# A change to a kernel

A Trainium2 kernel in raw Bass for eight cores. Each change is traced through the code before it is run; then its result is given, and at the end why.

## The inputs

From the reference program:

~~~python
D_MODEL = 1024
BATCH = 4
SEQ = 4096
DEPTH = 1
CTX_LEN = 256
GRID_W = 64
HEAD_DIM = 128
N_HEADS_GDN = 4
N_HEADS_RET = 4
W_GDN = N_HEADS_GDN * HEAD_DIM
W_RET = N_HEADS_RET * HEAD_DIM
MIX_WIDTH = W_GDN + W_RET
IN_COLS = 4 * W_GDN + 4 * N_HEADS_GDN + 4 * W_RET
CONV_K = 5
CHUNK = 64
D_FF = ((8 * D_MODEL + 3 * 256 - 1) // (3 * 256)) * 256
ROPE_THETA = 10000.0
ROPE_SEQ_PAIRS = 16
ROPE_ROW_PAIRS = 24
ROPE_COL_PAIRS = 24
HALF = HEAD_DIM // 2
NORM_EPS = 1e-6
def setup_inputs(seed: int = 0) -> dict:
    key = jax.random.key(seed)
    ks = jax.random.split(key, 19)
    f32 = jnp.float32
    def nrm(k, shape, scale):
        return scale * jax.random.normal(k, shape, f32)
    x = nrm(ks[0], (BATCH, SEQ, D_MODEL), 1.0)
    c = nrm(ks[1], (BATCH, D_MODEL), 1.0)
    ctx = nrm(ks[2], (BATCH, CTX_LEN, D_MODEL), 1.0)
    c_ctx = nrm(ks[3], (D_MODEL,), 1.0)
    ada_w = nrm(ks[4], (DEPTH, D_MODEL, 6 * D_MODEL), D_MODEL ** -0.5)
    ada_b = nrm(ks[5], (DEPTH, 6 * D_MODEL), 0.02)
    norm_mix_g = 1.0 + nrm(ks[6], (DEPTH, D_MODEL), 0.05)
    norm_ffn_g = 1.0 + nrm(ks[7], (DEPTH, D_MODEL), 0.05)
    w_in = nrm(ks[8], (DEPTH, D_MODEL, IN_COLS), D_MODEL ** -0.5)
    conv_w = nrm(ks[9], (DEPTH, CONV_K, 3 * W_GDN), CONV_K ** -0.5)
    gdn_a_log = jnp.log(jax.random.uniform(ks[10], (DEPTH, 2, N_HEADS_GDN), f32, 1.0, 16.0))
    dt = jnp.exp(jax.random.uniform(ks[11], (DEPTH, 2, N_HEADS_GDN), f32, math.log(1e-3), math.log(1e-1)))
    gdn_dt_bias = dt + jnp.log(-jnp.expm1(-dt))
    gdn_norm_g = 1.0 + nrm(ks[12], (DEPTH, HEAD_DIM), 0.05)
    heads = jnp.arange(N_HEADS_RET, dtype=f32)
    ret_decay_logit = jnp.log(2.0 ** (5.0 + heads) - 1.0) + nrm(ks[13], (DEPTH, 2, N_HEADS_RET), 0.01)
    ret_norm_g = 1.0 + nrm(ks[14], (DEPTH, HEAD_DIM), 0.05)
    w_out = nrm(ks[15], (DEPTH, MIX_WIDTH, D_MODEL), MIX_WIDTH ** -0.5)
    w_ffn_in = nrm(ks[16], (DEPTH, D_MODEL, 2 * D_FF), D_MODEL ** -0.5)
    w_ffn_out = nrm(ks[17], (DEPTH, D_FF, D_MODEL), D_FF ** -0.5)
    final_g = 1.0 + nrm(ks[18], (D_MODEL,), 0.05)
    return {"x": x, "c": c, "ctx": ctx, "c_ctx": c_ctx, "ada_w": ada_w, "ada_b": ada_b,
            "norm_mix_g": norm_mix_g, "norm_ffn_g": norm_ffn_g, "w_in": w_in, "conv_w": conv_w,
            "gdn_a_log": gdn_a_log, "gdn_dt_bias": gdn_dt_bias, "gdn_norm_g": gdn_norm_g,
            "ret_decay_logit": ret_decay_logit, "ret_norm_g": ret_norm_g, "w_out": w_out,
            "w_ffn_in": w_ffn_in, "w_ffn_out": w_ffn_out, "final_g": final_g}
~~~

## The kernel

This version passes the check below. Parts that the changes do not touch are left out, as marked.

~~~python
import contextlib
import numpy as np
import concourse.bass as bass
import concourse.mybir as mybir
from concourse.bass_utils import run_bass_kernel_spmd
F32 = mybir.dt.float32
BF16 = mybir.dt.bfloat16
U8 = mybir.dt.uint8
AF = mybir.ActivationFunctionType
ALU = mybir.AluOpType
CTX, LAT, DM, HD, C = 256, 4096, 1024, 128, 128
T = CTX + LAT
NCH = T // C
OWN0, OWN1 = 2, 18
NOWN = 16
DFF = 2816
EPS = 1e-6
QS = float(HD) ** -0.5
CB_I, CB_MI, CB_MS, CB_LM, CB_DIST, CB_ONES, NCB = 0, 1, 3, 5, 19, 21, 22
RO_GN, RO_RN, RO_AL, RO_DTB, RO_RL, NRS = 0, 128, 256, 264, 272, 280
RO_FG, RO_B1, RO_B2, NRO = 280, 1304, 2328, 3352
class Signal:
    counting = True
    def __init__(self, sem):
        self.sem = sem
        self.n = 0
        self.value = {}
    def up(self, *keys, by=1):
        self.n += by
        if Signal.counting:
            for k in keys:
                self.value[k] = self.n
        return self.sem, by
    def dma(self, *keys):
        return self.up(*keys, by=16)
    def at(self, *key):
        k = key[0] if len(key) == 1 else key
        if Signal.counting:
            return self.sem, 1
        return self.sem, self.value[k]
class Nothing:
    def then_inc(self, sem, by):
        return self
class Engine:
    def __init__(self, real):
        self.real = real
        self.had = {}
    def wait_ge(self, sem, value):
        if self.real is None or self.had.get(sem.num, 0) >= value:
            return
        self.had[sem.num] = value
        self.real.wait_ge(sem, value)
    def matmul(self, out, lhsT, rhs, start=True, stop=True):
        return self.real.matmul(out, lhsT, rhs, start=start, stop=stop) if self.real else Nothing()
    def transpose(self, out, in_, ident):
        return self.real.transpose(out, in_, ident) if self.real else Nothing()
    def activation(self, out, in_, func, **kw):
        return self.real.activation(out, in_, func, **kw) if self.real else Nothing()
    def copy(self, out, in_):
        return self.real.copy(out, in_) if self.real else Nothing()
    def tensor_copy(self, out, in_):
        return self.real.tensor_copy(out, in_) if self.real else Nothing()
    def tensor_tensor(self, out, a, b, op):
        return self.real.tensor_tensor(out, a, b, op) if self.real else Nothing()
    def tensor_scalar(self, out, a, s1, s2, op0, op1=None):
        if not self.real:
            return Nothing()
        if op1 is None:
            return self.real.tensor_scalar(out, a, s1, None, op0)
        return self.real.tensor_scalar(out, a, s1, s2, op0, op1)
    def scalar_tensor_tensor(self, out, a, s, b, op0, op1):
        return self.real.scalar_tensor_tensor(out, a, s, b, op0, op1) if self.real else Nothing()
    def copy_predicated(self, out, mask, data):
        return self.real.copy_predicated(out, mask, data) if self.real else Nothing()
    def memset(self, out, v):
        return self.real.memset(out, v) if self.real else Nothing()
    def dma_start(self, out, in_):
        return self.real.dma_start(out=out, in_=in_) if self.real else Nothing()
    def drain(self):
        return self.real.drain() if self.real else Nothing()
def interleave(gens):
    gens = list(gens)
    while gens:
        nxt = []
        for g in gens:
            try:
                yield next(g)
                nxt.append(g)
            except StopIteration:
                pass
        gens = nxt
def chain(gs):
    for g in gs:
        yield from g
def delayed(g, n):
    for _ in range(n):
        yield None
    yield from g
def prep_steps(g):
    for k in ("kp", "dec", "nA", "init"):
        yield (k, g, 0)
    for l in range(2, 8):
        yield ("X", g, l)
        yield ("ED", g, l)
def scan_steps(g, j):
    yield ("pk", g, j)
    yield ("pv", g, j)
    if g["full"]:
        yield ("pq", g, j)
    yield ("S", g, j)
def gdn_groups():
    fg = [(0, c0, [0, 1]) for c0 in [0] + list(range(OWN0, OWN1, 2))]
    rg = [(1, c0, [1, 0]) for c0 in [0] + list(range(NCH - 2, OWN0 - 1, -2))]
    out = []
    i = k = 0
    while i < len(fg) or k < len(rg):
        if k < len(rg):
            out.append(rg[k]); k += 1
        if i < len(fg) and k * len(fg) >= i * len(rg):
            out.append(fg[i]); i += 1
    last = {}
    groups = []
    for n, (d, c0, order) in enumerate(out):
        groups.append(dict(n=n, d=d, c0=c0, order=order, t=n % 4, s=n % 8, full=OWN0 <= c0 < OWN1))
    for g in groups:
        g["before"] = []
        for j in g["order"]:
            g["before"].append(last.get(g["d"]))
            last[g["d"]] = g["c0"] + j
    return groups
def gdn_schedule(groups):
    out = []
    prev = []
    for w0 in range(0, len(groups) + 4, 4):
        wave = groups[w0:w0 + 4]
        gens = [delayed(prep_steps(g), i) for i, g in enumerate(wave)]
        for d in range(2):
            sc = [scan_steps(g, j) for g in prev if g["d"] == d for j in range(2)]
            if sc:
                gens.append(chain(sc))
        out += [s for s in interleave(gens) if s is not None]
        prev = wave
    return out
def ret_schedule():
    def step(d, c):
        if OWN0 <= c < OWN1:
            yield ("qk", d, c)
        yield ("S", d, c)
    def batch():
        yield ("kz", 1, 0)
        yield ("batch", 1, 0)
# ... lines 152 to 154 left out
def build():
    nc = bass.Bass("TRN2", target_bir_lowering=False)
    def IN(name, shape):
        return nc.dram_tensor(name, list(shape), F32, kind="ExternalInput").ap()
# ... lines 159 to 164 left out
    out = nc.dram_tensor("out", [2048, DM], F32, kind="ExternalOutput").ap()
    adv = ada_w.rearrange("(k p) n -> p k n", p=128)
    wv = w_in.rearrange("(k p) n -> p k n", p=128)
    wov = w_out.rearrange("(k p) n -> p k n", p=128)
    wfov = w_fo.rearrange("(k p) n -> p k n", p=128)
    wfiv = w_fi.rearrange("(k p) n -> p k n", p=128)
    top = contextlib.ExitStack()
    def sig(name):
        return Signal(top.enter_context(nc.semaphore(name)))
    def SB(stack, name, shape, dt):
        return stack.enter_context(nc.sbuf_tensor(name, list(shape), dt))
    with top:
        banks = [top.enter_context(nc.psum_tensor("bank%d" % i, [128, 512], F32)) for i in range(8)]
        def bank16(i):
            return banks[i][:, :].bitcast(BF16)
# ... lines 180 to 184 left out
        idb = SB(top, "idb", [128, 128], BF16)
        def cb(i):
            i = i - 14 if i >= CB_DIST else i
            return cstf[:, i * 128:(i + 1) * 128]
        ones_f = cb(CB_ONES)
        MI = [cb(CB_MI), cb(CB_MI + 1)]; MS = [cb(CB_MS), cb(CB_MS + 1)]; DIST = [cb(CB_DIST), cb(CB_DIST + 1)]
        def LM8(d, l):
            return lm8[:, d * 7 + (l - 1), :, :]
        modT = SB(top, "modT", [128, 48, 2], F32)
        g1row = SB(top, "g1row", [128, DM], BF16); g2row = SB(top, "g2row", [128, DM], BF16)
        sc1 = SB(top, "sc1", [128, 8, 4], F32)
        sc2 = SB(top, "sc2", [128, 8, 2], F32)
# ... lines 197 to 206 left out
        yT = SB(top, "yT", [128, 8, 2048], BF16)
# ... lines 208 to 235 left out
        W_ = 256
        def bfv(base, k):
            return base[:, k * W_:(k + 1) * W_].rearrange("p (g x) -> p g x", x=128)
        def f32v(base, k):
            return base[:, k * W_:(k + 2) * W_].bitcast(F32).rearrange("p (g x) -> p g x", x=128)
# ... lines 241 to 267 left out
        wo = SB(top, "wo", [128, 8, DM], BF16)
        fgrow = SB(top, "fgrow", [128, DM], F32)
        wfo = SB(top, "wfo", [128, 22, DM], BF16)
        wst = [SB(top, "wst%d" % i, [128, 8, 512], BF16) for i in range(2)]
        x1 = SB(top, "x1", [128, 4, DM], F32)
        h2T = SB(top, "h2T", [128, 8, 512], BF16)
        aT = SB(top, "aT", [128, 22, 512], BF16)
        xob = [SB(top, "xob%d" % i, [128, DM], F32) for i in range(2)]
        fsq = [SB(top, "fsq%d" % i, [128, DM], BF16) for i in range(2)]
        fss = [SB(top, "fss%d" % i, [128, 4], F32) for i in range(2)]
        fxn = [SB(top, "fxn%d" % i, [128, DM], BF16) for i in range(2)]
        sg = [SB(top, "sg%d" % i, [128, 4, 512], BF16) for i in range(2)]
        ob = [SB(top, "ob%d" % i, [128, DM], F32) for i in range(2)]
        d_cst = sig("d_cst"); d_lmf = sig("d_lmf"); const = sig("const"); stage = sig("stage")
        d_cv = sig("d_cv"); d_bias = sig("d_bias"); d_adw = [sig("d_adw%d" % i) for i in range(2)]
        scv_ok = sig("scv_ok"); scb_ok = sig("scb_ok"); ada = sig("ada"); grow = sig("grow"); mod = sig("mod")
        d_xt = [sig("d_xt%d" % i) for i in range(2)]
# ... lines 285 to 298 left out
        d_row = sig("d_row"); d_ob = [sig("d_ob%d" % i) for i in range(2)]; wo_dve = sig("wo_dve"); wo_pool = sig("wo_pool")
        d_xo = [sig("d_xo%d" % i) for i in range(2)]; x1p = sig("x1p"); x1_ok = sig("x1_ok"); f_rstd = sig("f_rstd"); f_xn = sig("f_xn")
        f_tr = sig("f_tr"); f_ha = sig("f_ha"); f_hd = sig("f_hd"); d_wst = [sig("d_wst%d" % i) for i in range(2)]
        ffp = sig("ffp"); f_sg = sig("f_sg"); f_aT = sig("f_aT"); wfo_ok = sig("wfo_ok"); fop = sig("fop"); x2 = sig("x2")
        o_rstd = sig("o_rstd"); o_ok = sig("o_ok"); d_out = [sig("d_out%d" % i) for i in range(2)]
# ... lines 304 to 310 left out
        def bc(ap2d, n=2):
            return ap2d.unsqueeze(1).to_broadcast([128, n, 128])
        def fl(ap):
            return ap.rearrange("p g x -> p (g x)")
        def end_of(e, k):
            e.drain().then_inc(*stage.up((k, e.real is None)))
            e.wait_ge(stage.sem, 4 * k)
        def sp_program(sp):
# ... lines 319 to 338 left out
            sp.wait_ge(stage.sem, 4 * 3)
            sp.dma_start(fgrow[:], rowc[:, RO_FG:RO_FG + DM]).then_inc(*d_row.dma("fg"))
            for k in range(8):
                if k >= 2:
                    sp.wait_ge(*(wo_dve if k % 2 else wo_pool).at(k - 2))
                sp.dma_start(ob[k % 2][:], wov[:, k, :]).then_inc(*d_ob[k % 2].dma(("wo", k)))
            for grp in range(4):
                for bb in range(4):
                    blk = grp * 4 + bb
                    if blk >= 2:
                        sp.wait_ge(*x1_ok.at(blk - 2, 1))
                    sp.dma_start(xob[blk % 2][:], xo[blk * 128:(blk + 1) * 128, :]).then_inc(*d_xo[blk % 2].dma(blk))
                if grp == 0:
                    for j in range(22):
                        if j >= 2:
                            sp.wait_ge(*wfo_ok.at(j - 2))
                        else:
                            sp.wait_ge(*(wo_dve if j else wo_pool).at(6 + j))
                        sp.dma_start(ob[j % 2][:], wfov[:, j, :]).then_inc(*d_ob[j % 2].dma(("wfo", j)))
                for bb in range(4):
                    blk = grp * 4 + bb
                    sp.wait_ge(*o_ok.at(blk))
                    sp.dma_start(out[blk * 128:(blk + 1) * 128, :], ob[blk % 2][:]).then_inc(*d_out[blk % 2].dma(blk))
            sp.wait_ge(*d_out[0].at(14))
            sp.wait_ge(*d_out[1].at(15))
        def pe_program(pe):
            pe.wait_ge(*scv_ok.at("scv"))
# ... lines 366 to 535 left out
        def pe_ret(pe, h):
# ... lines 537 to 609 left out
            for oc in own:
                pe.wait_ge(*on_pool.at(h, oc))
                if oc >= 2:
                    pe.wait_ge(*y_ok.at(h, oc - 2))
                pe.transpose(bank16(6 + oc % 2)[:, 0:128], ysc[oc % 2][:], idb[:]).then_inc(*on_pe.up((h, oc)))
            pe.wait_ge(*y_ok.at(h, 15))
        def pe_ffn(pe):
            pe.wait_ge(*wo_dve.at(7))
            pe.wait_ge(*wo_pool.at(6))
            nst = 0
            for grp in range(4):
                for bb in range(4):
                    blk = grp * 4 + bb
                    for hf in range(2):
                        if blk >= 1:
                            pe.wait_ge(*x1_ok.at(blk - 1, hf))
                        if grp >= 1:
                            pe.wait_ge(*x2.at(blk - 1 if bb == 0 else grp * 4 - 1, 1))
                        for k in range(8):
                            m = pe.matmul(banks[hf][:, :], yT[:, k, blk * 128:(blk + 1) * 128], wo[:, k, hf * 512:(hf + 1) * 512], k == 0, k == 7)
                        m.then_inc(*x1p.up((blk, hf)))
                    pe.wait_ge(*f_xn.at(blk))
                    if blk >= 1:
                        pe.wait_ge(*f_ha.at(blk - 1))
                        pe.wait_ge(*f_hd.at(blk - 1))
                    for k in range(8):
                        m = pe.transpose(bank16(2 + k // 4)[:, (k % 4) * 128:(k % 4 + 1) * 128], fxn[blk % 2][:, k * 128:(k + 1) * 128], idb[:])
                    m.then_inc(*f_tr.up(blk))
                pe.wait_ge(*f_ha.at(grp * 4 + 3))
                pe.wait_ge(*f_hd.at(grp * 4 + 3))
                for j0 in range(0, 22, 4):
                    nj = min(4, 22 - j0)
                    pe.wait_ge(*d_wst[nst % 2].at(nst))
                    for jj in range(nj):
                        j = j0 + jj
                        if j >= 2:
                            pe.wait_ge(*f_sg.at(grp, j - 2))
                        elif grp >= 1:
                            pe.wait_ge(*f_sg.at(grp - 1, 20 + j))
                        for k in range(8):
                            m = pe.matmul(banks[4 + j % 2][:, :], wst[nst % 2][:, k, jj * 128:(jj + 1) * 128], h2T[:, k, :], k == 0, k == 7)
                        m.then_inc(*ffp.up((grp, "g", j), ("wst", nst)))
                    nst += 1
                    pe.wait_ge(*d_wst[nst % 2].at(nst))
                    for jj in range(nj):
                        j = j0 + jj
                        if j >= 2:
                            pe.wait_ge(*f_aT.at(grp, j - 2))
                        elif grp >= 1:
                            pe.wait_ge(*f_aT.at(grp - 1, 20 + j))
                        for k in range(8):
                            m = pe.matmul(banks[6 + j % 2][:, :], wst[nst % 2][:, k, jj * 128:(jj + 1) * 128], h2T[:, k, :], k == 0, k == 7)
                        m.then_inc(*ffp.up((grp, "u", j), ("wst", nst)))
                    nst += 1
                pe.wait_ge(*f_aT.at(grp, 21))
                pe.wait_ge(*wfo_ok.at(21))
                for bb in range(4):
                    blk = grp * 4 + bb
                    for hf in range(2):
                        if bb >= 1:
                            pe.wait_ge(*x2.at(blk - 1, hf))
                        for j in range(22):
                            m = pe.matmul(banks[hf][:, :], aT[:, j, bb * 128:(bb + 1) * 128], wfo[:, j, hf * 512:(hf + 1) * 512], j == 0, j == 21)
                        m.then_inc(*fop.up((blk, hf)))
        def act_program(act):
            act.wait_ge(*d_cv.at("cv"))
# ... lines 676 to 807 left out
        def act_ret(act, h):
# ... lines 809 to 863 left out
            for oc in own:
                act.wait_ge(*on_pe.at(h, oc))
                act.copy(yT[:, h, oc * 128:(oc + 1) * 128], bank16(6 + oc % 2)[:, 0:128]).then_inc(*y_ok.up((h, oc)))
        def act_ffn(act):
            for grp in range(4):
                for bb in range(4):
                    blk = grp * 4 + bb
                    i = blk % 2
                    act.wait_ge(*x1_ok.at(blk, 1))
                    if blk >= 2:
                        act.wait_ge(*f_xn.at(blk - 2))
                    if grp >= 1:
                        act.wait_ge(*o_ok.at(grp * 4 - 1))
                    act.activation(fsq[i][:], x1[:, bb, :], AF.Square, accum_out=fss[i][:, 0:1]).then_inc(*f_rstd.up(("sq", blk)))
                    act.wait_ge(*f_rstd.at("sq", blk))
                    act.activation(fss[i][:, 1:2], fss[i][:, 0:1], AF.Ln, bias=EPS, scale=1.0 / DM).then_inc(*f_rstd.up(("ln", blk)))
                    act.wait_ge(*f_rstd.at("ln", blk))
                    act.activation(fss[i][:, 2:3], fss[i][:, 1:2], AF.Exp, scale=-0.5).then_inc(*f_rstd.up(("rs", blk)))
                    act.wait_ge(*f_tr.at(blk))
                    for k in range(4):
                        m = act.activation(h2T[:, k, bb * 128:(bb + 1) * 128], bank16(2)[:, k * 128:(k + 1) * 128], AF.Identity,
                                           bias=sc2[:, k, 1:2], scale=sc2[:, k, 0:1])
                    m.then_inc(*f_ha.up(blk))
                for j in range(22):
                    act.wait_ge(*ffp.at(grp, "g", j))
                    if j >= 8:
                        act.wait_ge(*f_aT.at(grp, j - 8))
                    act.activation(sg[(j // 4) % 2][:, j % 4, :], banks[4 + j % 2][:, :], AF.Silu).then_inc(*f_sg.up((grp, j)))
                for bb in range(4):
                    blk = grp * 4 + bb
                    i = blk % 2
                    act.wait_ge(*x2.at(blk, 1))
                    if blk >= 2:
                        act.wait_ge(*o_ok.at(blk - 2))
                    act.activation(fsq[i][:], x1[:, bb, :], AF.Square, accum_out=fss[i][:, 0:1]).then_inc(*o_rstd.up(("sq", blk)))
                    act.wait_ge(*o_rstd.at("sq", blk))
                    act.activation(fss[i][:, 1:2], fss[i][:, 0:1], AF.Ln, bias=EPS, scale=1.0 / DM).then_inc(*o_rstd.up(("ln", blk)))
                    act.wait_ge(*o_rstd.at("ln", blk))
                    act.activation(fss[i][:, 2:3], fss[i][:, 1:2], AF.Exp, scale=-0.5).then_inc(*o_rstd.up(("rs", blk)))
        def dve_program(dve):
# ... lines 904 to 907 left out
            dve.tensor_copy(idb[:], cstf[:, 0:128]).then_inc(*const.up("idb"))
# ... lines 909 to 923 left out
            dve.tensor_copy(sc2[:, :, 1], modT[:, 24:32, 0]).then_inc(*mod.up("sc2"))
# ... lines 925 to 1058 left out
        def dve_rope(dve, i, bank, c0, G):
            pv3 = bank[:, 0:G * 128].rearrange("p (g x) -> p g x", x=128)
            t1 = pv3[:, :, 0:64]; t2 = pv3[:, :, 64:128]
            cosv = cs_sb[:, c0:c0 + G, 0:64]; sinv = cs_sb[:, c0:c0 + G, 64:128]
            dve.tensor_tensor(rts[i][:, 0, 0:G, :], t1, cosv, ALU.mult)
            dve.tensor_tensor(rts[i][:, 1, 0:G, :], t2, sinv, ALU.mult)
            dve.tensor_tensor(rts[i][:, 2, 0:G, :], t1, sinv, ALU.mult)
            return dve.tensor_tensor(rts[i][:, 3, 0:G, :], t2, cosv, ALU.mult)
# ... lines 1067 to 1134 left out
        def dve_ffn(dve):
            for k in range(1, 8, 2):
                dve.wait_ge(*d_ob[1].at("wo", k))
                dve.tensor_tensor(wo[:, k, :], ob[1][:], g1row[:], ALU.mult).then_inc(*wo_dve.up(k))
            for grp in range(4):
                for bb in range(4):
                    blk = grp * 4 + bb
                    i = blk % 2
                    dve.wait_ge(*d_xo[i].at(blk))
                    if grp >= 1:
                        dve.wait_ge(*o_ok.at(grp * 4 - 1))
                    for hf in range(2):
                        dve.wait_ge(*x1p.at(blk, hf))
                        dve.tensor_tensor(x1[:, bb, hf * 512:(hf + 1) * 512], banks[hf][:, :], xob[i][:, hf * 512:(hf + 1) * 512], ALU.add).then_inc(*x1_ok.up((blk, hf)))
                    dve.wait_ge(*f_rstd.at("rs", blk))
                    if blk >= 2:
                        dve.wait_ge(*f_tr.at(blk - 2))
                    dve.tensor_scalar(fxn[i][:], x1[:, bb, :], fss[i][:, 2:3], None, ALU.mult).then_inc(*f_xn.up(blk))
                    dve.wait_ge(*f_tr.at(blk))
                    for k in range(4, 8):
                        m = dve.tensor_scalar(h2T[:, k, bb * 128:(bb + 1) * 128], bank16(3)[:, (k - 4) * 128:(k - 3) * 128],
                                              sc2[:, k, 0:1], sc2[:, k, 1:2], ALU.mult, ALU.add)
                    m.then_inc(*f_hd.up(blk))
                for j in range(22):
                    dve.wait_ge(*ffp.at(grp, "u", j))
                    dve.wait_ge(*f_sg.at(grp, j))
                    if grp >= 1:
                        dve.wait_ge(*fop.at(grp * 4 - 1, 1))
                    dve.tensor_tensor(aT[:, j, :], banks[6 + j % 2][:, :], sg[(j // 4) % 2][:, j % 4, :], ALU.mult).then_inc(*f_aT.up((grp, j)))
                    if grp == 0:
                        dve.wait_ge(*d_ob[j % 2].at("wfo", j))
                        dve.tensor_tensor(wfo[:, j, :], ob[j % 2][:], g2row[:], ALU.mult).then_inc(*wfo_ok.up(j))
                for bb in range(4):
                    blk = grp * 4 + bb
                    i = blk % 2
                    for hf in range(2):
                        dve.wait_ge(*fop.at(blk, hf))
                        dve.wait_ge(*f_xn.at(grp * 4 + 3))
                        dve.tensor_tensor(x1[:, bb, hf * 512:(hf + 1) * 512], banks[hf][:, :], x1[:, bb, hf * 512:(hf + 1) * 512], ALU.add).then_inc(*x2.up((blk, hf)))
                    dve.wait_ge(*o_rstd.at("rs", blk))
                    if blk >= 2:
                        dve.wait_ge(*d_out[i].at(blk - 2))
                    else:
                        dve.wait_ge(*wfo_ok.at(21))
                    dve.wait_ge(*d_row.at("fg"))
                    dve.scalar_tensor_tensor(ob[i][:], x1[:, bb, :], fss[i][:, 2:3], fgrow[:], ALU.mult, ALU.mult).then_inc(*o_ok.up(blk))
        def pool_program(pool):
            end_of(pool, 1)
            pool.dma_start(wab[:], w_ab.rearrange("(k p) n -> p k n", p=128)).then_inc(*d_wab.dma("wab"))
            for h in range(4):
                for w, col in (("k", 512 + h * 128), ("v", 1024 + h * 128), ("q", h * 128), ("z", 1536 + h * 128)):
                    if w == "k" and h > 0:
                        pool.wait_ge(*zp.at(h - 1, 15))
                    elif w == "v":
                        pool.wait_ge(*proj.at(h, "k", 8))
                    elif w == "q":
                        pool.wait_ge(*proj.at(h, "v", 8))
                    elif w == "z":
                        pool.wait_ge(*proj.at(h, "q", 4))
                    pool.dma_start(wq[:], wv[:, :, col:col + 128]).then_inc(*d_wq.dma((h, w)))
                pool.wait_ge(*q_ok.at(h))
                if h > 0:
                    pool.wait_ge(*y_ok.at(h - 1, 15))
                for d in range(2):
                    pool.memset(Sf[d][:], 0.0)
                    pool.memset(Sb[d][:], 0.0)
                pool.memset(oacc[:], 0.0).then_inc(*zero.up(h))
                pool.wait_ge(*zero.at(h))
                pool_waves(pool, h)
                for oc in own:
                    pool.wait_ge(*on_dve.at(h, oc))
                    if oc >= 2:
                        pool.wait_ge(*on_pe.at(h, oc - 2))
                    else:
                        pool.wait_ge(*z_ok.at(h, 15))
                    pool.tensor_tensor(ysc[oc % 2][:], junk[:, 128 + (oc % 2) * 128:256 + (oc % 2) * 128], zs[:, oc, :], ALU.mult).then_inc(*on_pool.up((h, oc)))
            end_of(pool, 2)
            for c0, G in kgroups:
                m = pool.dma_start(cs_sb[:, c0:c0 + G, :], cs[:, c0:c0 + G, :])
                m.then_inc(*d_cs.dma("all"))
            for h in range(4, 8):
                pool_ret(pool, h)
            end_of(pool, 3)
            pool_ffn(pool)
# ... lines 1219 to 1251 left out
        def pool_first(h, c):
            return order_of[c] == 0
# ... lines 1254 to 1307 left out
        def pool_ffn(pool):
            for k in range(0, 8, 2):
                pool.wait_ge(*d_ob[0].at("wo", k))
                pool.tensor_tensor(wo[:, k, :], ob[0][:], g1row[:], ALU.mult).then_inc(*wo_pool.up(k))
            nst = 0
            for grp in range(4):
                for j0 in range(0, 22, 4):
                    nj = min(4, 22 - j0)
                    for half in range(2):
                        if nst >= 2:
                            pool.wait_ge(*ffp.at("wst", nst - 2))
                        pool.dma_start(wst[nst % 2][:, :, 0:nj * 128], wfiv[:, :, half * DFF + j0 * 128:half * DFF + (j0 + nj) * 128]).then_inc(*d_wst[nst % 2].dma(nst))
                        nst += 1
        programs = dict(sync=sp_program, tensor=pe_program, scalar=act_program, vector=dve_program, gpsimd=pool_program)
        signals = [s for s in locals().values() if isinstance(s, Signal)]
        signals += [s for ring in (d_adw, d_xt, d_rw, d_ob, d_xo, d_wst, d_out) for s in ring]
# ... lines 1324 to 1336 left out
def _flipseq(a):
    return np.concatenate([a[:CTX][::-1], a[CTX:][::-1]], axis=0)
def _rope_tables():
    rows = LAT // 64
    row = np.repeat(np.arange(rows, dtype=np.float32), 64)
    col = np.tile(np.arange(64, dtype=np.float32), rows)
# ... lines 1343 to 1345 left out
    def aa(pos, n):
        inv = (np.float32(10000.0) ** (-np.arange(n, dtype=np.float32) / np.float32(n))).astype(np.float32)
        return pos[:, None] * inv[None, :]
# ... lines 1349 to 1450 left out
~~~

## The check

Each version is built for the chip and then run in the instruction-level simulator with its race detector on. The run must end, and the outputs must be finite and agree with the reference within bounds. A version can fail by a data race, a semaphore race, a deadlock, NaN or inf, wrong values, a read of memory that it has not written, or a refusal by the build. The simulator fills memory that was never written with NaN and refuses most reads of bytes that still belong to an earlier tile.

## Change 1, to the kernel above

~~~diff
--- before.py
+++ after.py
@@ -268,16 +268,16 @@
         wo = SB(top, "wo", [128, 8, DM], BF16)
         fgrow = SB(top, "fgrow", [128, DM], F32)
         wfo = SB(top, "wfo", [128, 22, DM], BF16)
-        wst = [SB(top, "wst%d" % i, [128, 8, 512], BF16) for i in range(2)]
-        x1 = SB(top, "x1", [128, 4, DM], F32)
-        h2T = SB(top, "h2T", [128, 8, 512], BF16)
+        wst = [SB(top, "wst%d" % i, [128, 8, 2, 256], BF16) for i in range(3)]
+        x1 = [SB(top, "x1%d" % i, [128, 4, DM], F32) for i in range(2)]
         aT = SB(top, "aT", [128, 22, 512], BF16)
-        xob = [SB(top, "xob%d" % i, [128, DM], F32) for i in range(2)]
-        fsq = [SB(top, "fsq%d" % i, [128, DM], BF16) for i in range(2)]
-        fss = [SB(top, "fss%d" % i, [128, 4], F32) for i in range(2)]
+        fsq = SB(top, "fsq", [128, DM], BF16)
+        fss = [SB(top, "fss%d" % i, [128, 4], F32) for i in range(2)]; oss2 = [SB(top, "oss2%d" % i, [128, 4], F32) for i in range(2)]
         fxn = [SB(top, "fxn%d" % i, [128, DM], BF16) for i in range(2)]
-        sg = [SB(top, "sg%d" % i, [128, 4, 512], BF16) for i in range(2)]
+        sg = [SB(top, "sg%d" % i, [128, 512], BF16) for i in range(3)]
         ob = [SB(top, "ob%d" % i, [128, DM], F32) for i in range(2)]
+        wstage = [x1[1][:, i, :] for i in range(3)]
+        wstage += [aT[:, 4 * i:4 * i + 4, :].rearrange("p a x -> p (a x)").bitcast(F32) for i in range(5)]
         d_cst = sig("d_cst"); d_lmf = sig("d_lmf"); const = sig("const"); stage = sig("stage")
         d_cv = sig("d_cv"); d_bias = sig("d_bias"); d_adw = [sig("d_adw%d" % i) for i in range(2)]
         scv_ok = sig("scv_ok"); scb_ok = sig("scb_ok"); ada = sig("ada"); grow = sig("grow"); mod = sig("mod")
@@ -296,10 +296,10 @@
         r_k = sig("r_k"); r_v = sig("r_v"); r_q = sig("r_q"); r_z = sig("r_z"); r_rot = sig("r_rot"); r_kt = sig("r_kt"); r_qt = sig("r_qt")
         r_ktp = sig("r_ktp"); r_qtp = sig("r_qtp"); r_kT = sig("r_kT"); r_vt = sig("r_vt"); r_qT = sig("r_qT"); r_zs = sig("r_zs")
         rc_act = sig("rc_act"); rc_dve = sig("rc_dve"); kz = sig("kz"); kzp = sig("kzp")
-        d_row = sig("d_row"); d_ob = [sig("d_ob%d" % i) for i in range(2)]; wo_dve = sig("wo_dve"); wo_pool = sig("wo_pool")
-        d_xo = [sig("d_xo%d" % i) for i in range(2)]; x1p = sig("x1p"); x1_ok = sig("x1_ok"); f_rstd = sig("f_rstd"); f_xn = sig("f_xn")
-        f_tr = sig("f_tr"); f_ha = sig("f_ha"); f_hd = sig("f_hd"); d_wst = [sig("d_wst%d" % i) for i in range(2)]
-        ffp = sig("ffp"); f_sg = sig("f_sg"); f_aT = sig("f_aT"); wfo_ok = sig("wfo_ok"); fop = sig("fop"); x2 = sig("x2")
+        d_row = sig("d_row"); d_wo = [sig("d_wo%d" % i) for i in range(8)]; d_ob = [sig("d_ob%d" % i) for i in range(2)]; wo_dve = sig("wo_dve"); wo_pool = sig("wo_pool")
+        d_x1 = [sig("d_x1%d" % i) for i in range(4)]; x1p = sig("x1p"); x1_ok = sig("x1_ok"); f_rstd = sig("f_rstd"); f_xn = sig("f_xn")
+        f_tr = sig("f_tr"); f_ha = sig("f_ha"); f_hd = sig("f_hd"); d_wst = [sig("d_wst%d" % i) for i in range(3)]
+        ffg = sig("ffg"); ffu = sig("ffu"); f_sg = sig("f_sg"); f_aT = sig("f_aT"); wfo_ok = sig("wfo_ok"); fop = sig("fop"); x2 = sig("x2")
         o_rstd = sig("o_rstd"); o_ok = sig("o_ok"); d_out = [sig("d_out%d" % i) for i in range(2)]
         groups = gdn_groups()
         waves = gdn_schedule(groups)
@@ -339,26 +339,23 @@
             sp.wait_ge(stage.sem, 4 * 3)
             sp.dma_start(fgrow[:], rowc[:, RO_FG:RO_FG + DM]).then_inc(*d_row.dma("fg"))
             for k in range(8):
-                if k >= 2:
-                    sp.wait_ge(*(wo_dve if k % 2 else wo_pool).at(k - 2))
-                sp.dma_start(ob[k % 2][:], wov[:, k, :]).then_inc(*d_ob[k % 2].dma(("wo", k)))
-            for grp in range(4):
-                for bb in range(4):
-                    blk = grp * 4 + bb
-                    if blk >= 2:
-                        sp.wait_ge(*x1_ok.at(blk - 2, 1))
-                    sp.dma_start(xob[blk % 2][:], xo[blk * 128:(blk + 1) * 128, :]).then_inc(*d_xo[blk % 2].dma(blk))
-                if grp == 0:
-                    for j in range(22):
-                        if j >= 2:
-                            sp.wait_ge(*wfo_ok.at(j - 2))
-                        else:
-                            sp.wait_ge(*(wo_dve if j else wo_pool).at(6 + j))
-                        sp.dma_start(ob[j % 2][:], wfov[:, j, :]).then_inc(*d_ob[j % 2].dma(("wfo", j)))
-                for bb in range(4):
-                    blk = grp * 4 + bb
-                    sp.wait_ge(*o_ok.at(blk))
-                    sp.dma_start(out[blk * 128:(blk + 1) * 128, :], ob[blk % 2][:]).then_inc(*d_out[blk % 2].dma(blk))
+                sp.dma_start(wstage[k], wov[:, k, :]).then_inc(*d_wo[k].dma(k))
+            for bb in range(4):
+                sp.dma_start(x1[0][:, bb, :], xo[bb * 128:(bb + 1) * 128, :]).then_inc(*d_x1[bb].dma(bb))
+            for j in range(2):
+                sp.dma_start(ob[j][:], wfov[:, j, :]).then_inc(*d_ob[j].dma(("wfo", j)))
+            sp.wait_ge(*wo_dve.at("staged"))
+            sp.wait_ge(*wo_pool.at("staged"))
+            for bb in range(4):
+                sp.dma_start(x1[1][:, bb, :], xo[(4 + bb) * 128:(5 + bb) * 128, :]).then_inc(*d_x1[bb].dma(4 + bb))
+            for j in range(2, 22):
+                sp.wait_ge(*wfo_ok.at(j - 2))
+                sp.dma_start(ob[j % 2][:], wfov[:, j, :]).then_inc(*d_ob[j % 2].dma(("wfo", j)))
+            for blk in range(16):
+                sp.wait_ge(*o_ok.at(blk))
+                sp.dma_start(out[blk * 128:(blk + 1) * 128, :], ob[blk % 2][:]).then_inc(*d_out[blk % 2].dma(blk))
+                if blk < 8:
+                    sp.dma_start(x1[blk // 4][:, blk % 4, :], xo[(blk + 8) * 128:(blk + 9) * 128, :]).then_inc(*d_x1[blk % 4].dma(blk + 8))
             sp.wait_ge(*d_out[0].at(14))
             sp.wait_ge(*d_out[1].at(15))
         def pe_program(pe):
@@ -613,62 +610,68 @@
                     pe.wait_ge(*y_ok.at(h, oc - 2))
                 pe.transpose(bank16(6 + oc % 2)[:, 0:128], ysc[oc % 2][:], idb[:]).then_inc(*on_pe.up((h, oc)))
             pe.wait_ge(*y_ok.at(h, 15))
+        def pe_outproj(pe, blk):
+            for hf in range(2):
+                if blk >= 1:
+                    pe.wait_ge(*x1_ok.at(blk - 1, hf))
+                if 4 <= blk and blk % 4 == 0 and blk >= 8:
+                    pe.wait_ge(*x2.at(blk - 5, hf))
+                for k in range(8):
+                    m = pe.matmul(banks[hf][:, :], yT[:, k, blk * 128:(blk + 1) * 128], wo[:, k, hf * 512:(hf + 1) * 512], k == 0, k == 7)
+                m.then_inc(*x1p.up((blk, hf)))
+        def pe_normT(pe, blk):
+            pe.wait_ge(*f_xn.at(blk))
+            if blk >= 1:
+                pe.wait_ge(*f_ha.at(blk - 1))
+                pe.wait_ge(*f_hd.at(blk - 1))
+            for k in range(8):
+                m = pe.transpose(bank16(2 + k // 4)[:, (k % 4) * 128:(k % 4 + 1) * 128], fxn[blk % 2][:, k * 128:(k + 1) * 128], idb[:])
+            m.then_inc(*f_tr.up(blk))
         def pe_ffn(pe):
-            pe.wait_ge(*wo_dve.at(7))
-            pe.wait_ge(*wo_pool.at(6))
-            nst = 0
+            pe.wait_ge(*wo_dve.at("staged"))
+            pe.wait_ge(*wo_pool.at("staged"))
+            for bb in range(4):
+                pe_outproj(pe, bb)
+                if bb:
+                    pe_normT(pe, bb - 1)
+            pe_normT(pe, 3)
             for grp in range(4):
-                for bb in range(4):
-                    blk = grp * 4 + bb
-                    for hf in range(2):
-                        if blk >= 1:
-                            pe.wait_ge(*x1_ok.at(blk - 1, hf))
-                        if grp >= 1:
-                            pe.wait_ge(*x2.at(blk - 1 if bb == 0 else grp * 4 - 1, 1))
-                        for k in range(8):
-                            m = pe.matmul(banks[hf][:, :], yT[:, k, blk * 128:(blk + 1) * 128], wo[:, k, hf * 512:(hf + 1) * 512], k == 0, k == 7)
-                        m.then_inc(*x1p.up((blk, hf)))
-                    pe.wait_ge(*f_xn.at(blk))
-                    if blk >= 1:
-                        pe.wait_ge(*f_ha.at(blk - 1))
-                        pe.wait_ge(*f_hd.at(blk - 1))
-                    for k in range(8):
-                        m = pe.transpose(bank16(2 + k // 4)[:, (k % 4) * 128:(k % 4 + 1) * 128], fxn[blk % 2][:, k * 128:(k + 1) * 128], idb[:])
-                    m.then_inc(*f_tr.up(blk))
                 pe.wait_ge(*f_ha.at(grp * 4 + 3))
                 pe.wait_ge(*f_hd.at(grp * 4 + 3))
-                for j0 in range(0, 22, 4):
-                    nj = min(4, 22 - j0)
-                    pe.wait_ge(*d_wst[nst % 2].at(nst))
-                    for jj in range(nj):
-                        j = j0 + jj
-                        if j >= 2:
-                            pe.wait_ge(*f_sg.at(grp, j - 2))
-                        elif grp >= 1:
-                            pe.wait_ge(*f_sg.at(grp - 1, 20 + j))
-                        for k in range(8):
-                            m = pe.matmul(banks[4 + j % 2][:, :], wst[nst % 2][:, k, jj * 128:(jj + 1) * 128], h2T[:, k, :], k == 0, k == 7)
-                        m.then_inc(*ffp.up((grp, "g", j), ("wst", nst)))
-                    nst += 1
-                    pe.wait_ge(*d_wst[nst % 2].at(nst))
-                    for jj in range(nj):
-                        j = j0 + jj
-                        if j >= 2:
-                            pe.wait_ge(*f_aT.at(grp, j - 2))
-                        elif grp >= 1:
-                            pe.wait_ge(*f_aT.at(grp - 1, 20 + j))
-                        for k in range(8):
-                            m = pe.matmul(banks[6 + j % 2][:, :], wst[nst % 2][:, k, jj * 128:(jj + 1) * 128], h2T[:, k, :], k == 0, k == 7)
-                        m.then_inc(*ffp.up((grp, "u", j), ("wst", nst)))
-                    nst += 1
-                pe.wait_ge(*f_aT.at(grp, 21))
-                pe.wait_ge(*wfo_ok.at(21))
+                for j in range(22):
+                    t = grp * 11 + j // 2
+                    if j % 2 == 0:
+                        pe.wait_ge(*d_wst[t % 3].at(t))
+                    if j >= 2:
+                        pe.wait_ge(*f_sg.at(grp, j - 2))
+                    elif grp >= 1:
+                        pe.wait_ge(*f_sg.at(grp - 1, 20 + j))
+                    for k in range(8):
+                        m = pe.matmul(banks[4 + j % 2][:, :], wst[t % 3][:, k, 0, (j % 2) * 128:(j % 2 + 1) * 128], yT[:, k, grp * 512:(grp + 1) * 512], k == 0, k == 7)
+                    m.then_inc(*ffg.up((grp, j)))
+                    if j >= 2:
+                        pe.wait_ge(*f_aT.at(grp, j - 2))
+                    elif grp >= 1:
+                        pe.wait_ge(*f_aT.at(grp - 1, 20 + j))
+                    for k in range(8):
+                        m = pe.matmul(banks[6 + j % 2][:, :], wst[t % 3][:, k, 1, (j % 2) * 128:(j % 2 + 1) * 128], yT[:, k, grp * 512:(grp + 1) * 512], k == 0, k == 7)
+                    m.then_inc(*ffu.up((grp, j), ("wst", t)))
+                    if grp < 3 and j in (2, 6, 10, 14):
+                        pe_outproj(pe, grp * 4 + 4 + (j - 2) // 4)
+                    if grp < 3 and j in (6, 10, 14, 18):
+                        pe_normT(pe, grp * 4 + 4 + (j - 6) // 4)
+                if grp < 3:
+                    pe.wait_ge(*x1_ok.at(grp * 4 + 7, 1))
                 for bb in range(4):
                     blk = grp * 4 + bb
                     for hf in range(2):
                         if bb >= 1:
                             pe.wait_ge(*x2.at(blk - 1, hf))
                         for j in range(22):
+                            if blk == 0:
+                                pe.wait_ge(*wfo_ok.at(j))
+                            if bb == 0:
+                                pe.wait_ge(*f_aT.at(grp, j))
                             m = pe.matmul(banks[hf][:, :], aT[:, j, bb * 128:(bb + 1) * 128], wfo[:, j, hf * 512:(hf + 1) * 512], j == 0, j == 21)
                         m.then_inc(*fop.up((blk, hf)))
         def act_program(act):
@@ -864,42 +867,52 @@
             for oc in own:
                 act.wait_ge(*on_pe.at(h, oc))
                 act.copy(yT[:, h, oc * 128:(oc + 1) * 128], bank16(6 + oc % 2)[:, 0:128]).then_inc(*y_ok.up((h, oc)))
+        def act_norm(act, blk):
+            i = blk % 2
+            act.wait_ge(*x1_ok.at(blk, 1))
+            if blk >= 2:
+                act.wait_ge(*f_xn.at(blk - 2))
+            act.activation(fsq[:], x1[blk // 4 % 2][:, blk % 4, :], AF.Square, accum_out=fss[i][:, 0:1]).then_inc(*f_rstd.up(("sq", blk)))
+            act.wait_ge(*f_rstd.at("sq", blk))
+            act.activation(fss[i][:, 1:2], fss[i][:, 0:1], AF.Ln, bias=EPS, scale=1.0 / DM).then_inc(*f_rstd.up(("ln", blk)))
+            act.wait_ge(*f_rstd.at("ln", blk))
+            act.activation(fss[i][:, 2:3], fss[i][:, 1:2], AF.Exp, scale=-0.5).then_inc(*f_rstd.up(("rs", blk)))
+        def act_h2T(act, blk):
+            act.wait_ge(*f_tr.at(blk))
+            for k in range(4):
+                m = act.activation(yT[:, k, blk * 128:(blk + 1) * 128], bank16(2)[:, k * 128:(k + 1) * 128], AF.Identity,
+                                   bias=sc2[:, k, 1:2], scale=sc2[:, k, 0:1])
+            m.then_inc(*f_ha.up(blk))
         def act_ffn(act):
+            for bb in range(4):
+                act_norm(act, bb)
+                act_h2T(act, bb)
             for grp in range(4):
-                for bb in range(4):
-                    blk = grp * 4 + bb
-                    i = blk % 2
-                    act.wait_ge(*x1_ok.at(blk, 1))
-                    if blk >= 2:
-                        act.wait_ge(*f_xn.at(blk - 2))
-                    if grp >= 1:
-                        act.wait_ge(*o_ok.at(grp * 4 - 1))
-                    act.activation(fsq[i][:], x1[:, bb, :], AF.Square, accum_out=fss[i][:, 0:1]).then_inc(*f_rstd.up(("sq", blk)))
-                    act.wait_ge(*f_rstd.at("sq", blk))
-                    act.activation(fss[i][:, 1:2], fss[i][:, 0:1], AF.Ln, bias=EPS, scale=1.0 / DM).then_inc(*f_rstd.up(("ln", blk)))
-                    act.wait_ge(*f_rstd.at("ln", blk))
-                    act.activation(fss[i][:, 2:3], fss[i][:, 1:2], AF.Exp, scale=-0.5).then_inc(*f_rstd.up(("rs", blk)))
-                    act.wait_ge(*f_tr.at(blk))
-                    for k in range(4):
-                        m = act.activation(h2T[:, k, bb * 128:(bb + 1) * 128], bank16(2)[:, k * 128:(k + 1) * 128], AF.Identity,
-                                           bias=sc2[:, k, 1:2], scale=sc2[:, k, 0:1])
-                    m.then_inc(*f_ha.up(blk))
                 for j in range(22):
-                    act.wait_ge(*ffp.at(grp, "g", j))
-                    if j >= 8:
-                        act.wait_ge(*f_aT.at(grp, j - 8))
-                    act.activation(sg[(j // 4) % 2][:, j % 4, :], banks[4 + j % 2][:, :], AF.Silu).then_inc(*f_sg.up((grp, j)))
+                    act.wait_ge(*ffg.at(grp, j))
+                    if j >= 3:
+                        act.wait_ge(*f_aT.at(grp, j - 3))
+                    elif grp:
+                        act.wait_ge(*f_aT.at(grp - 1, 21))
+                    act.activation(sg[j % 3][:], banks[4 + j % 2][:, :], AF.Silu).then_inc(*f_sg.up((grp, j)))
+                    if grp < 3 and j in (4, 8, 12, 16):
+                        act_norm(act, grp * 4 + 4 + (j - 4) // 4)
+                    if grp < 3 and j in (7, 11, 15, 19):
+                        act_h2T(act, grp * 4 + 4 + (j - 7) // 4)
                 for bb in range(4):
                     blk = grp * 4 + bb
                     i = blk % 2
                     act.wait_ge(*x2.at(blk, 1))
                     if blk >= 2:
                         act.wait_ge(*o_ok.at(blk - 2))
-                    act.activation(fsq[i][:], x1[:, bb, :], AF.Square, accum_out=fss[i][:, 0:1]).then_inc(*o_rstd.up(("sq", blk)))
+                    act.wait_ge(*f_rstd.at("sq", min(grp * 4 + 7, 15)))
+                    if bb:
+                        act.wait_ge(*o_rstd.at("sq", blk - 1))
+                    act.activation(fsq[:], x1[grp % 2][:, bb, :], AF.Square, accum_out=oss2[i][:, 0:1]).then_inc(*o_rstd.up(("sq", blk)))
                     act.wait_ge(*o_rstd.at("sq", blk))
-                    act.activation(fss[i][:, 1:2], fss[i][:, 0:1], AF.Ln, bias=EPS, scale=1.0 / DM).then_inc(*o_rstd.up(("ln", blk)))
+                    act.activation(oss2[i][:, 1:2], oss2[i][:, 0:1], AF.Ln, bias=EPS, scale=1.0 / DM).then_inc(*o_rstd.up(("ln", blk)))
                     act.wait_ge(*o_rstd.at("ln", blk))
-                    act.activation(fss[i][:, 2:3], fss[i][:, 1:2], AF.Exp, scale=-0.5).then_inc(*o_rstd.up(("rs", blk)))
+                    act.activation(oss2[i][:, 2:3], oss2[i][:, 1:2], AF.Exp, scale=-0.5).then_inc(*o_rstd.up(("rs", blk)))
         def dve_program(dve):
             dve.wait_ge(*d_lmf.at("lmf"))
             for g in range(2):
@@ -1132,52 +1145,66 @@
                 if oc >= 2:
                     dve.wait_ge(*on_pool.at(h, oc - 2))
                 dve.tensor_scalar(junkE[:, 2 * (oc % 2), :], oacc[:, oc, :], ross[:, 0, oc:oc + 1], ross[:, 3, oc:oc + 1], ALU.subtract, ALU.mult).then_inc(*on_dve.up((h, oc)))
+        def dve_x1(dve, blk):
+            x = x1[blk // 4 % 2]
+            dve.wait_ge(*d_x1[blk % 4].at(blk))
+            for hf in range(2):
+                dve.wait_ge(*x1p.at(blk, hf))
+                dve.tensor_tensor(x[:, blk % 4, hf * 512:(hf + 1) * 512], banks[hf][:, :], x[:, blk % 4, hf * 512:(hf + 1) * 512], ALU.add).then_inc(*x1_ok.up((blk, hf)))
+        def dve_xn(dve, blk):
+            i = blk % 2
+            dve.wait_ge(*f_rstd.at("rs", blk))
+            if blk >= 2:
+                dve.wait_ge(*f_tr.at(blk - 2))
+            dve.tensor_scalar(fxn[i][:], x1[blk // 4 % 2][:, blk % 4, :], fss[i][:, 2:3], None, ALU.mult).then_inc(*f_xn.up(blk))
+        def dve_h2T(dve, blk):
+            dve.wait_ge(*f_tr.at(blk))
+            for k in range(4, 8):
+                m = dve.tensor_scalar(yT[:, k, blk * 128:(blk + 1) * 128], bank16(3)[:, (k - 4) * 128:(k - 3) * 128],
+                                      sc2[:, k, 0:1], sc2[:, k, 1:2], ALU.mult, ALU.add)
+            m.then_inc(*f_hd.up(blk))
         def dve_ffn(dve):
-            for k in range(1, 8, 2):
-                dve.wait_ge(*d_ob[1].at("wo", k))
-                dve.tensor_tensor(wo[:, k, :], ob[1][:], g1row[:], ALU.mult).then_inc(*wo_dve.up(k))
+            for k in (1, 3, 4, 5, 6, 7):
+                dve.wait_ge(*d_wo[k].at(k))
+                m = dve.tensor_tensor(wo[:, k, :], wstage[k], g1row[:], ALU.mult)
+            m.then_inc(*wo_dve.up("staged"))
+            for bb in range(4):
+                dve_x1(dve, bb)
+                dve_xn(dve, bb)
+                dve_h2T(dve, bb)
             for grp in range(4):
-                for bb in range(4):
-                    blk = grp * 4 + bb
-                    i = blk % 2
-                    dve.wait_ge(*d_xo[i].at(blk))
-                    if grp >= 1:
-                        dve.wait_ge(*o_ok.at(grp * 4 - 1))
-                    for hf in range(2):
-                        dve.wait_ge(*x1p.at(blk, hf))
-                        dve.tensor_tensor(x1[:, bb, hf * 512:(hf + 1) * 512], banks[hf][:, :], xob[i][:, hf * 512:(hf + 1) * 512], ALU.add).then_inc(*x1_ok.up((blk, hf)))
-                    dve.wait_ge(*f_rstd.at("rs", blk))
-                    if blk >= 2:
-                        dve.wait_ge(*f_tr.at(blk - 2))
-                    dve.tensor_scalar(fxn[i][:], x1[:, bb, :], fss[i][:, 2:3], None, ALU.mult).then_inc(*f_xn.up(blk))
-                    dve.wait_ge(*f_tr.at(blk))
-                    for k in range(4, 8):
-                        m = dve.tensor_scalar(h2T[:, k, bb * 128:(bb + 1) * 128], bank16(3)[:, (k - 4) * 128:(k - 3) * 128],
-                                              sc2[:, k, 0:1], sc2[:, k, 1:2], ALU.mult, ALU.add)
-                    m.then_inc(*f_hd.up(blk))
                 for j in range(22):
-                    dve.wait_ge(*ffp.at(grp, "u", j))
+                    dve.wait_ge(*ffu.at(grp, j))
                     dve.wait_ge(*f_sg.at(grp, j))
                     if grp >= 1:
                         dve.wait_ge(*fop.at(grp * 4 - 1, 1))
-                    dve.tensor_tensor(aT[:, j, :], banks[6 + j % 2][:, :], sg[(j // 4) % 2][:, j % 4, :], ALU.mult).then_inc(*f_aT.up((grp, j)))
+                    else:
+                        dve.wait_ge(*wo_dve.at("staged"))
+                        dve.wait_ge(*wo_pool.at("staged"))
+                    dve.tensor_tensor(aT[:, j, :], banks[6 + j % 2][:, :], sg[j % 3][:], ALU.mult).then_inc(*f_aT.up((grp, j)))
                     if grp == 0:
                         dve.wait_ge(*d_ob[j % 2].at("wfo", j))
                         dve.tensor_tensor(wfo[:, j, :], ob[j % 2][:], g2row[:], ALU.mult).then_inc(*wfo_ok.up(j))
+                    if grp < 3 and j in (3, 7, 11, 15):
+                        dve_x1(dve, grp * 4 + 4 + (j - 3) // 4)
+                    if grp < 3 and j in (5, 9, 13, 17):
+                        dve_xn(dve, grp * 4 + 4 + (j - 5) // 4)
+                    if grp < 3 and j in (7, 11, 15, 19):
+                        dve_h2T(dve, grp * 4 + 4 + (j - 7) // 4)
                 for bb in range(4):
                     blk = grp * 4 + bb
                     i = blk % 2
                     for hf in range(2):
                         dve.wait_ge(*fop.at(blk, hf))
                         dve.wait_ge(*f_xn.at(grp * 4 + 3))
-                        dve.tensor_tensor(x1[:, bb, hf * 512:(hf + 1) * 512], banks[hf][:, :], x1[:, bb, hf * 512:(hf + 1) * 512], ALU.add).then_inc(*x2.up((blk, hf)))
+                        dve.tensor_tensor(x1[grp % 2][:, bb, hf * 512:(hf + 1) * 512], banks[hf][:, :], x1[grp % 2][:, bb, hf * 512:(hf + 1) * 512], ALU.add).then_inc(*x2.up((blk, hf)))
                     dve.wait_ge(*o_rstd.at("rs", blk))
                     if blk >= 2:
                         dve.wait_ge(*d_out[i].at(blk - 2))
                     else:
                         dve.wait_ge(*wfo_ok.at(21))
                     dve.wait_ge(*d_row.at("fg"))
-                    dve.scalar_tensor_tensor(ob[i][:], x1[:, bb, :], fss[i][:, 2:3], fgrow[:], ALU.mult, ALU.mult).then_inc(*o_ok.up(blk))
+                    dve.scalar_tensor_tensor(ob[i][:], x1[grp % 2][:, bb, :], oss2[i][:, 2:3], fgrow[:], ALU.mult, ALU.mult).then_inc(*o_ok.up(blk))
         def pool_program(pool):
             end_of(pool, 1)
             pool.dma_start(wab[:], w_ab.rearrange("(k p) n -> p k n", p=128)).then_inc(*d_wab.dma("wab"))
@@ -1306,21 +1333,20 @@
                 pool.wait_ge(*on_pool.at(h, "g", oc))
                 pool.tensor_tensor(ysc[i][:], junkE[:, 2 * i + 1, :], zs[:, oc, :], ALU.mult).then_inc(*on_pool.up((h, oc)))
         def pool_ffn(pool):
-            for k in range(0, 8, 2):
-                pool.wait_ge(*d_ob[0].at("wo", k))
-                pool.tensor_tensor(wo[:, k, :], ob[0][:], g1row[:], ALU.mult).then_inc(*wo_pool.up(k))
-            nst = 0
-            for grp in range(4):
-                for j0 in range(0, 22, 4):
-                    nj = min(4, 22 - j0)
-                    for half in range(2):
-                        if nst >= 2:
-                            pool.wait_ge(*ffp.at("wst", nst - 2))
-                        pool.dma_start(wst[nst % 2][:, :, 0:nj * 128], wfiv[:, :, half * DFF + j0 * 128:half * DFF + (j0 + nj) * 128]).then_inc(*d_wst[nst % 2].dma(nst))
-                        nst += 1
+            for t in range(44):
+                if t >= 3:
+                    pool.wait_ge(*ffu.at("wst", t - 3))
+                for half in range(2):
+                    c = half * DFF + (t % 11) * 256
+                    pool.dma_start(wst[t % 3][:, :, half, :], wfiv[:, :, c:c + 256]).then_inc(*d_wst[t % 3].dma(t))
+                if t == 2:
+                    for k in (0, 2):
+                        pool.wait_ge(*d_wo[k].at(k))
+                        m = pool.tensor_tensor(wo[:, k, :], wstage[k], g1row[:], ALU.mult)
+                    m.then_inc(*wo_pool.up("staged"))
         programs = dict(sync=sp_program, tensor=pe_program, scalar=act_program, vector=dve_program, gpsimd=pool_program)
         signals = [s for s in locals().values() if isinstance(s, Signal)]
-        signals += [s for ring in (d_adw, d_xt, d_rw, d_ob, d_xo, d_wst, d_out) for s in ring]
+        signals += [s for ring in (d_adw, d_xt, d_rw, d_ob, d_x1, d_wst, d_out, d_wo) for s in ring]
         Signal.counting = True
         for p in programs.values():
             p(Engine(None))
~~~

### Trace

1. Hunks in order.
 - Buffers: `wst` becomes three [128,8,2,256] slots. `x1` becomes two. `h2T` and `xob` go, `fsq` becomes single, `oss2` is new, and `sg` becomes three slots. `wstage` aliases x1[1] rows 0-2 and aT rows 0-19.
 - Signals: d_wo ×8, d_x1 ×4, d_wst ×3, and ffp splits into ffg/ffu.
 - SP: eight wo loads, four x1[0] loads, two wfo loads, then x1[1] loads after "staged". Later x1 loads follow the output stores.
 - PE: `pe_outproj` (banks 0,1) and `pe_normT` (banks 2,3) are interleaved with the gate/up matmuls (banks 4-7). yT serves as h2T.
 - ACT, DVE: matching `act_norm`, `act_h2T`, `dve_x1`, `dve_xn`, `dve_h2T`.
 - Pool: a 44-trip wst loop with wo rows 0 and 2 at t=2. The signal list gains d_x1 and d_wo.

2. Space per partition: wst 16384→24576, x1 16384→32768, h2T -8192, xob -8192, fsq -2048, sg 8192→3072, oss2 +32. Net growth is 1056 bytes. The total cannot be formed and the growth is small. Semaphores grow by 12: 8 + 2 + 1 + 1.

3. wstage shapes. `aT[:, 4*i:4*i+4, :]` is 2048 bf16, which is 1024 F32 after the bitcast, matching one wov row. Rows 3..7 take aT 0-3 up to 16-19, so aT 20 and 21 are untouched. Rows 0-2 take x1[1]. Who consumes them? DVE takes k = 1,3,4,5,6,7 and Pool takes 0 and 2, so all eight are covered. One increment on the last of each list covers the earlier ones: DVE is a strict FIFO, and a Pool instruction completes only when all eight cores have, each core running its share in order. PE waits on both "staged" values before reading wo.

4. Reuse of staging. SP overwrites x1[1] only after `wo_dve.at("staged")` and `wo_pool.at("staged")`. DVE writes aT in grp 0 after the same waits. Both overwrites are ordered. The first writes to these buffers come after SP's wait on stage 12.

5. wst. Each t posts two DMAs on d_wst[t%3], and the last value kept is 32 for t=0, 32 for t=2, 64 for t=3, so PE waits for the sum of both. t=3 is issued after `ffu.at("wst", 0)`, whose value is that of the odd j, after the last read of slot 0. PE had waited for 32 before that. At t=43 the slot is 1 and the value 32·15=480, with Pool having waited for t=40. No ambiguity exists in this ring.

6. d_x1, prologue. SP issues `sp.dma_start(x1[0][:, bb, :], ...)` with `d_x1[bb].dma(bb)`, recording 16 on each. Then it issues two wfo loads, waits for both "staged", and issues x1[1] with `d_x1[bb].dma(4 + bb)`, recording 32. Is the second DMA on d_x1[0] issued only after the first has landed?
 The "staged" values come from DVE and Pool after waits on d_wo only. DVE performs `dve_x1(dve, 0)`, with its wait `d_x1[0]` ≥ 16, after posting "staged". SP therefore does not wait for anything that implies d_x1[0] reached 16. Both DMAs can be in flight on one semaphore.

7. Could queue order close step 6? Both come from SP. The Trainium skill's DMA page states that completion is not FIFO per issuing engine, and that when two in-flight DMAs share one semaphore, a wait can pass on the later DMA's early increments. So `dve.wait_ge(*d_x1[0].at(0))`, value 16, can be met by increments of the load for block 4 while x1[0] row 0 is still landing. The same holds for bb = 1, 2, 3. The old code did not have this: each xob load waited for `x1_ok.at(blk - 2, 1)`, which followed DVE's wait on the earlier load. That wait went with the removed block.

8. d_x1, later trips. Block 8 is loaded after o_ok(0). DVE posts that after grp 0's j loop, which contains dve_x1(4..7), so d_x1[0] ≥ 32 was already awaited. Blocks 12-15 follow o_ok(4..7), after dve_x1(8..11). These are ordered. x1[0] rows are also free by then: the out-norm Square and the DVE product precede o_ok. Only the prologue pair is open.

9. yT as h2T. ACT and DVE write block blk after f_tr(blk). PE issues normT(blk) after outproj(blk), and matmuls complete in program order, so the outproj read of that block is over. FFN matmuls wait for f_ha and f_hd of grp*4+3.

10. Banks 0/1. outproj(4) waits for x1_ok(3,hf). outproj(8) waits for x2(3,hf). Down-projection grp 0 waits for x1_ok(7,1). For grp 3, blk 12 has no x2 wait, yet PE waits for f_aT(3,0), which DVE posts after x2(11,1), so bank 0 has been read. Banks 2/3 are held by f_ha and f_hd of blk-1; banks 4-7 by f_sg and f_aT of j-2, with 20+j of the previous group at j<2.

11. Small buffers. sg slot j%3 waits for f_aT j-3. fss[i] waits for f_xn blk-2, fxn[i] for f_tr blk-2, and oss2[i] for o_ok blk-2. The single fsq has its "sq" wait before every next Square.

12. Deadlock trial, grp 0. PE posts x1p(4) after j=2, DVE adds at j=3, ACT norms at j=4, DVE scales at j=5, PE transposes after j=6, ACT and DVE evacuate at j=7. The last chain is 14, 15, 16, 17, 18, 19. No wait looks ahead of its producer. SP's wfo loads follow wfo_ok j-2, and ob is refilled for output after wfo_ok(21).

13. Weighing. The operands, banks and rings elsewhere are ordered. The one open place is steps 6-7: d_x1[0..3] each take two unordered DMAs while DVE waits for 16. It needs no special schedule to exist as an unordered increment, and is met at the start of the FFN stage. The stale x1 read that it permits is its consequence, so a semaphore race is the expected first report. The doubt is whether the detector orders two DMAs of one queue.

Verdict before the run: it fails with a semaphore race (chance of passing: 14 in 100).

### Result

The version failed with a semaphore race.

~~~text
SemaphoreRace: DVE (I-33748) waits for semaphore $207 d_x10 >= 16, which can be met by SP (I-148) (incremented it to 16) and also by SP (I-156) (incremented it to 32): on hardware the wait may pass after either.
~~~

## Trying a fix

Step 6 found it: $207 is `d_x1[0]`, I-33748 is the wait in `dve_x1(dve, 0)` for 16, I-148 is the `x1[0]` row 0 load and I-156 the block 4 load that takes the count to 32. Rows 1 to 3 share the slip.

~~~diff
--- before.py
+++ after.py
@@ -348,4 +348,5 @@
             sp.wait_ge(*wo_pool.at("staged"))
             for bb in range(4):
+                sp.wait_ge(*d_x1[bb].at(bb))
                 sp.dma_start(x1[1][:, bb, :], xo[(4 + bb) * 128:(5 + bb) * 128, :]).then_inc(*d_x1[bb].dma(4 + bb))
             for j in range(2, 22):
~~~

SP now sees each `d_x1[bb]` reach 16 before it issues the load of block 4 + bb, so that load's increments follow those DVE counts. The new waits depend only on DMAs already issued, so they close no cycle, and they add no buffer or semaphore. Blocks 8 to 15 are already ordered by `o_ok`. The remaining risk is a second fault that the first one hid. Chance of passing: 87 in 100.

The patched version passed the check.

The run confirms that holding SP until `d_x1[bb]` reaches 16 ends the race, and that no second fault stops the check; the patched version was not run on a chip. The patch cures the fault, for all four rows. It gives up an overlap: the load of block 4 + bb, and the SP loads behind it, can no longer be issued while row bb of `x1[0]` is landing. Both prefetches stay.

## Why change 1 failed

An increment that a `>=` wait did not count is safe if it is ordered after the wait or after the increments that the wait counted; here it was ordered after neither. The Trainium skill's DMA page adds that completion is not FIFO per issuing engine. By that page a chip could be harmed too: DVE could add to a row of `x1[0]` still landing (not run). Before the change, `x1_ok.at(blk - 2, 1)` gave the order.

The trace in hindsight. The forecast before the first run was right. Steps 6 and 7 decided it, and their argument holds. Step 8's order for blocks 8 to 15 holds too. The recount gives 1056 bytes, 12 more semaphores and 480 for t = 43. Step 7's "each xob load" holds only from block 2 on: blocks 0 and 1, the first on their semaphores, had no such wait. The result settles step 13's doubt: the detector does not order these two DMAs of one SP queue. The patched version, which adds only SP's waits on `d_x1`, passed, so the simulator found no fault in the bank, `yT`, staging and deadlock closings of steps 3 to 5 and 9 to 12. No deciding step rested on left-out lines.

To carry over. When a change prefetches a second round of loads on a ring of DMA semaphores, check for each reused semaphore on which a consumer waits for the earlier count alone that the issuer's waits imply either that the earlier load has landed or that the consumer has already waited for it. Queue order does not give that, and a wait on another signal, such as `o_ok` here, gives it only if that signal is posted after one of the two.
